# A change to a kernel

A Trainium2 kernel in Tile. Each change is traced through the code before it is run; then its result is given, and at the end why.

## The inputs

From the reference program:

~~~python
D_MODEL = 1024
BATCH = 1
SEQ = 512
DEPTH = 2
MEM_LEN = 256
BRANCH_WIDTH = D_MODEL // 2
N_BRANCH = 4
RWKV_HEAD_DIM = 64
RWKV_HEADS = BRANCH_WIDTH // RWKV_HEAD_DIM
RWKV_LORA = 64
RWKV_GN_EPS = 64e-5
MLA_NOPE = 64
MLA_ROPE = 32
MLA_V = 64
MLA_HEADS = BRANCH_WIDTH // MLA_V
MLA_Q_LORA = 3 * D_MODEL // 8
MLA_KV_LORA = D_MODEL // 4
ROPE_THETA = 10000.0
Q_BLOCK = 128
CONV_KERNEL = 31
XATTN_HEADS = 4
XATTN_HEAD_DIM = BRANCH_WIDTH // XATTN_HEADS
DEEPNORM_ALPHA = (2.0 * DEPTH) ** 0.25
DEEPNORM_BETA = (8.0 * DEPTH) ** -0.25
LN_EPS = 1e-5
RMS_EPS = 1e-6
MASK_VALUE = -1e30
RWKV_SHIFT_COLS = 3 * BRANCH_WIDTH + 2 * RWKV_LORA
SPLIT_SIZES = (
    RWKV_SHIFT_COLS, BRANCH_WIDTH,
    MLA_Q_LORA, MLA_KV_LORA, MLA_ROPE, BRANCH_WIDTH,
    2 * BRANCH_WIDTH, BRANCH_WIDTH,
    BRANCH_WIDTH, BRANCH_WIDTH,
    N_BRANCH * D_MODEL,
)
SPLIT_POINTS = tuple(int(s) for s in np.cumsum(SPLIT_SIZES)[:-1])
IN_COLS = int(sum(SPLIT_SIZES))
~~~

The reference program's inputs, by name, type and shape:

~~~text
x: float32 [1, 512, 1024]
mem: float32 [1, 256, 1024]
positions: int32 [1, 512]
w_in: float32 [2, 1024, 10016]
b_gate: float32 [2, 4, 1024]
rwkv_mu: float32 [2, 1664]
rwkv_w0: float32 [2, 512]
rwkv_w2: float32 [2, 64, 512]
rwkv_a0: float32 [2, 512]
rwkv_a2: float32 [2, 64, 512]
rwkv_k_k: float32 [2, 512]
rwkv_k_a: float32 [2, 512]
rwkv_r_k: float32 [2, 8, 64]
rwkv_lnx_g: float32 [2, 512]
rwkv_lnx_b: float32 [2, 512]
mla_q_norm: float32 [2, 384]
mla_w_uq: float32 [2, 384, 768]
mla_kv_norm: float32 [2, 256]
mla_w_ukv: float32 [2, 256, 1024]
conv_w: float32 [2, 31, 512]
conv_b: float32 [2, 512]
conv_ln_g: float32 [2, 512]
conv_ln_b: float32 [2, 512]
xattn_w_mem_kv: float32 [2, 1024, 1024]
w_o_branch: float32 [2, 4, 512, 1024]
w_out: float32 [2, 1024, 1024]
ln_g: float32 [2, 1024]
ln_b: float32 [2, 1024]
~~~

## The kernel

This version passes the check below. Parts that the changes do not touch are left out, as marked.

~~~python
import math
from contextlib import ExitStack
import numpy as np
import concourse.bass as bass
import concourse.tile as tile
from concourse import mybir
from concourse._compat import with_exitstack
F32 = mybir.dt.float32
F32R = mybir.dt.float32r
BF16 = mybir.dt.bfloat16
F16 = mybir.dt.float16
I32 = mybir.dt.int32
U8 = mybir.dt.uint8
AF = mybir.ActivationFunctionType
ALU = mybir.AluOpType
AX = mybir.AxisListType
PSUM = bass.MemoryType.PSUM
DRAM = bass.MemoryType.DRAM
LAYERS = 2
SEQ = 512
DM = 1024
U_SLOTS = 32
ORDER = ["z0", "m0", "m1", "z2", "m2", "m4", "z3", "m3", "m5"]
LOOK = 4
GATHER = 3000.0
WR = 2
WH = 6
WS = 3
SPARE = 1024.0
RECENT = 12000.0
ALPHA = (2.0 * LAYERS) ** 0.25
KAPPA = 0.5 * math.exp(-0.5)
GN_EPS = 64e-5
LN_EPS = 1e-5
# ... lines 35 to 58 left out
class Plan:
# ... lines 60 to 62 left out
        if a == b:
            return cls.SAME.get(a, 0.0)
        return 220.0 if b == "PE" else 185.0 if a == "PE" else 130.0 if a else 0.0
    def __init__(self, keep):
        self.keep = keep
        self.clk = {"PE": 0.0, "ACT": 0.0, "DVE": 0.0, "POOL": 0.0}
        self.t = self.queue = self.wires = 0.0
        self.cut, self.cuts, self.tiled = (128, 128), 0, -1e9
        self.tasks = []
# ... lines 72 to 77 stand in the diff
            t, e = self.done.get(n, (0.0, eng))
            s = max(s, t + self.lat(e, eng))
        return s
# ... lines 81 to 88 stand in the diff
        self.end(eng, t, outs, ins)
        self.t = max(self.t, t)
    def shape(self, k, m, quick=False):
        if (k, m) != self.cut:
            self.clk["PE"] += 98.0 if self.cut != (128, 128) or (k, m) != (128, 128) else 0.0
            if (k, m) == (128, 128) and not quick:
                self.clk["PE"] += 108.0
            self.cut = k, m
            self.cuts += 1
            self.tiled = self.clk["PE"]
    def dma(self, size, outs, ins):
        t = max(self.queue, self.start("DMA", [n for n in outs if self.done.get(n, ("", ""))[1] != "DMA"], ins)) + 475.0
        self.queue = t
        self.wires = max(self.wires, t + 650.0) + size / 360.0
        self.end("DMA", self.wires + 900.0, outs, ins)
    def slot(self, key, bufs, name):
        q = self.slots.setdefault(key, [])
        q.append(name)
        if len(q) > bufs:
            self.done[name] = (self.seen.get(q.pop(0), 0.0), "")
    def spawn(self, gen, t=None):
        self.tasks.append([self.t if t is None else t, gen, None])
    def _step(self, task):
        self.t = task[0]
        try:
            cond = next(task[1])
        except StopIteration:
            self.tasks.remove(task)
# ... lines 117 to 120 left out
    def run(self, stream):
        blocked, over, last = None, False, 0.0
        while True:
            now = self.now()
            for task in self.tasks:
                if callable(task[2]) and task[2]():
                    task[0], task[2] = max(task[0], now), None
                elif task[2] == "slack":
                    task[0] = max(task[0], self.clk["DVE"])
            if self.cut != (128, 128):
                last = now
            wait = last + GATHER if self.cut == (128, 128) and not over else 0.0
            due = min((x for x in self.tasks if not callable(x[2])),
                      key=lambda x: max(x[0], wait) if x[2] == "small" else x[0], default=None)
            at = due and (max(due[0], wait) if due[2] == "small" else due[0])
            if blocked == "pe" or callable(blocked) and blocked() or isinstance(blocked, float) and blocked <= now:
                blocked = None
            if due is not None and at <= now:
                self._step(due)
            elif blocked is None and not over:
                self.t = now
                try:
                    blocked = next(stream)
                except StopIteration:
                    over = True
            else:
                times = [due[0]] if due is not None else []
                if isinstance(blocked, float):
                    times.append(blocked)
                if times:
                    last = 0.0
                    self.clk["PE"] = max(now, min(times))
                elif over and not self.tasks:
                    return
                else:
                    raise RuntimeError("nothing can go on")
    def when(self, *aps):
        return max(self.done.get(a.tensor.name, (0.0, ""))[0] for a in aps) + self.lat("", "PE")
    def due(self, *aps):
        self.t = max(self.t, *(self.done.get(a.tensor.name, (0.0, ""))[0] for a in aps))
    def now(self):
        return self.clk["PE"]
def _names(*aps):
    return [a.tensor.name for a in aps if hasattr(a, "tensor")]
class Engine:
    def __init__(self, plan, eng, key):
        self.plan, self.eng, self.key = plan, eng, key
    def __getattr__(self, name):
        f = getattr(self.eng, name)
        def call(*a, **k):
# ... lines 171 to 173 left out
            for d in (o if name in ("activation", "copy") or self.key == "POOL" else i).shape[1:]:
                n *= d
            if self.key == "ACT":
                c = (65 if isinstance(k.get("scale", 0.0), (int, float)) else 270) + 0.83 * n
            elif self.key == "POOL":
                c = 200 + 167 * n if k.get("op") == ALU.pow else 250 + 1.6 * n
            elif name == "scalar_tensor_tensor":
                c = 100 + 1.07 * n
            elif name in ("tensor_scalar", "tensor_copy"):
# ... lines 183 to 186 left out
            outs = _names(o, k.get("accum_out"))
            self.plan.op(self.key, c, outs, [x for x in _names(*args) if x not in outs])
            return self.plan.keep(f(*a, **k))
        return call
class Space:
    def __init__(self, plan, pool, bufs):
        self.plan, self.pool, self.bufs, self.live = plan, pool, bufs, 0
    def take(self, shape, name, n=1, how="pe"):
        while self.live > self.bufs - n:
            yield lambda: self.live <= self.bufs - n
        self.live += n
        ts = [self.tile(shape, F32, "ps", name + "x" * i) for i in range(n)]
        self.plan.due(*ts)
        yield how
        return ts
    def free(self, n=1):
        self.live -= n
    def tile(self, shape, dt, tag, name, bufs=None):
# ... lines 205 to 212 stand in the diff
    def MM(o, lhsT, rhs, start, stop, four=False):
        n = 1
        for d in rhs.shape[1:]:
            n *= d
        k, m = lhsT.shape[0], lhsT.shape[-1]
        plan.shape(64 if k <= 64 else 128, 64 if m <= 64 else 128, lhsT.dtype == F16)
        if max(k, m) <= 64:
            c = max(0.42 * n + 1.0, 29.0) if four else max(0.83 * n + 12.0, 59.0)
        elif rhs.dtype != F32 or n < 16:
            c = max(0.4167 * n + 13.0, 109.0) * (2 if rhs.dtype == F32 else 1)
        elif m <= 64:
# ... lines 224 to 227 left out
        plan.keep(nc.tensor.matmul(o, lhsT, rhs, start=start, stop=stop))
    def TR(o, i):
        plan.shape(128, 128)
        plan.op("PE", 109.0, _names(o), _names(i))
        plan.keep(nc.tensor.transpose(o, i, ident))
    def DMA(o, i, name=None):
        n = 512
        for d in o.shape[1:]:
            n *= d
        plan.dma(n, [name] if name else _names(o), _names(i))
        plan.keep(nc.sync.dma_start(o, i))
    def pool(bufs, **k):
        return Space(plan, ctx.enter_context(tc.tile_pool(bufs=bufs, **k)), bufs)
# ... lines 241 to 247 stand in the diff
    pa = pool(2, name="pa", space=PSUM)
    pg = Space(plan, None, 0)
    bank = [None, 0]
    def banks(bufs):
        if bank[0]:
            bank[0].close()
        bank[0] = ExitStack()
        bank[1] += 1
        pg.pool = bank[0].enter_context(tc.tile_pool(name=f"pg{bank[1]}", bufs=bufs, space=PSUM, reuse_waits="tile"))
# ... lines 257 to 263 stand in the diff
    def dump(name, ap):
        if dbg and name in dbg:
            DMA(dbg[name], ap)
    cst = cp.tile([128, NCST], F32, tag="cst", name="cst")
    def cc(n):
        return cst[:, CCOL[n][0]:CCOL[n][1]]
    ident, bones2 = cc("ident"), cc("bones2")
    reset = cp.tile([128, 256], BF16, tag="reset", name="reset")
    lvm = cp.tile([128, 3, 64], U8, tag="lvm", name="lvm")
# ... lines 273 to 286 left out
    def constants():
        DMA(cst, A["cst"])
        t = u("lvm32", 192, I32)
        DMA(t, A["lvm"])
        once = u("once")
        DMA(once, A["once"])
        pi = cp.tile([128, 4], I32, tag="pos", name="pos")
        DMA(pi, A["pos"])
# ... lines 295 to 303 left out
    def params(l):
        prm = cp.tile([128, NP], F32, tag="prm", name=f"prm{l}", bufs=2)
        DMA(prm, A["prm"][l])
# ... lines 307 to 311 left out
        hp = cp.tile([128, 8], F32, tag="hprm", name=f"hprm{l}", bufs=2)
        V.tensor_scalar(out=hp, in0=prm[:, g:g + 8], scalar1=0.5, scalar2=None, op0=ALU.mult)
        om = cp.tile([128, 17], F32, tag="om", name=f"om{l}", bufs=2)
        V.tensor_scalar(out=om[:, 0:13], in0=prm[:, 0:13], scalar1=-1.0, scalar2=1.0, op0=ALU.mult, op1=ALU.add)
        ka = PCOL["k_a"]
        V.tensor_scalar(out=om[:, 13:17], in0=prm[:, ka:ka + 4], scalar1=-1.0, scalar2=1.0, op0=ALU.mult, op1=ALU.add)
# ... lines 318 to 321 left out
    def rotary(pi, invf):
# ... lines 323 to 330 left out
        V.tensor_scalar(out=n, in0=ang, scalar1=1.0 / (2.0 * math.pi), scalar2=magic, op0=ALU.mult, op1=ALU.add)
        V.tensor_scalar(out=n, in0=n, scalar1=magic, scalar2=None, op0=ALU.subtract)
        rest = 2.0 * math.pi
        for p in (6.0, 0.28125, 15.0 / 8192.0, 27.0 / 2 ** 18, None):
            piece = rest if p is None else p
            rest -= piece
            V.scalar_tensor_tensor(out=ang, in0=n, scalar=-piece, in1=ang, op0=ALU.mult, op1=ALU.add)
            yield
        V.tensor_scalar(out=ang, in0=ang, scalar1=3.1415925, scalar2=-3.1415925, op0=ALU.min, op1=ALU.max)
        S.activation(sin.rearrange("p a b -> p (a b)"), ang, AF.Sin)
        V.scalar_tensor_tensor(out=n, in0=ang, scalar=-1.0, in1=ang, op0=ALU.mult, op1=ALU.max)
        V.tensor_scalar(out=n, in0=n, scalar1=-1.0, scalar2=math.pi / 2, op0=ALU.mult, op1=ALU.add)
        S.activation(cos.rearrange("p a b -> p (a b)"), n, AF.Sin)
        angles.append(True)
    def split(dst_h, dst_l, src):
# ... lines 346 to 352 stand in the diff
        raw = wp.tile([128, 1024], F32, tag="wr", name=name, bufs=WR)[:, 0:cols]
        DMA(raw, src)
        ws = [[] for _ in parts]
        def run():
            e = 0
            for i, (w, c) in enumerate(zip(ws, parts)):
                if last:
                    h, lo = (u(f"{name}{n}{i}", 512, F32R) for n in "hl")
                else:
                    while wlive["hl"] == WH:
                        yield lambda: wlive["hl"] < WH
                    wlive["hl"] += 1
                    h = wp.tile([128, 512], F32R, tag="wh", name=f"{name}h{i}")[:, 0:c]
                    lo = wp.tile([128, 512], F32R, tag="wl", name=f"{name}l{i}")[:, 0:c]
# ... lines 367 to 377 stand in the diff
        return ws
    def free(n=1):
        wlive["hl"] -= n
    def mm3(o, lh, ll, rh, rl, first, last):
        MM(o, lh, rl, start=first, stop=False)
        MM(o, lh, rh, start=False, stop=False)
        MM(o, ll, rh, start=False, stop=last)
    def part(xs, k):
        while len(xs) <= k:
# ... lines 387 to 409 stand in the diff
            if k % 4 == 3:
                free()
            if k < 7:
                yield
        return ps
    def wide(get, ps, lhs, wait=None):
        for k in range(8):
            h, lo = yield from get()
            if wait:
                yield from wait(k)
            for b in range(len(ps)):
                xh, xl = lhs(k, b)
                mm3(ps[b], xh, xl, h, lo, k == 0, k == 7)
# ... lines 423 to 425 left out
    def narrow(get, cols, blocks, name, lhs, after):
        wb = []
        for b in range(blocks):
            ps = pp.tile([128, cols], F32, tag="pp", name=f"{name}{b}")
            for k in range(8):
                if len(wb) <= k // 2:
                    wb.append((yield from get()))
                h, lo = wb[k // 2]
                c = slice(cols * (k % 2), cols * (k % 2) + cols)
                xh, xl = lhs(k, b)
                mm3(ps, xh, xl, h[:, c], lo[:, c], k == 0, k == 7)
# ... lines 437 to 441 left out
    def rstd_of(dst, src, scale, eps):
        n = src.shape[-1]
        if isinstance(scale, float):
            G.tensor_scalar(out=dst, in0=src, scalar1=scale, scalar2=eps, op0=ALU.mult, op1=ALU.add)
        else:
            G.tensor_tensor(out=dst, in0=src, in1=scale, op=ALU.mult)
            G.tensor_scalar(out=dst, in0=dst, scalar1=1.0, scalar2=eps, op0=ALU.mult, op1=ALU.add)
# ... lines 449 to 454 left out
    TOK = [A["xtok"]] + [None] * LAYERS
    phase = [None]
    def open_phase(name):
        phase[0] = ExitStack()
        return Space(plan, phase[0].enter_context(tc.tile_pool(name=name, bufs=1, reuse_waits="tile")), 1)
    def close_phase():
        phase[0].close()
    def memory_items(l):
        ms = []
        res = {}
        def load(pool):
            raws = []
            for i in range(4):
                raws.append(u(f"mr{i}_{l}"))
                DMA(raws[i], A["memT"][:, 512 * i:512 * i + 512])
            hl = [[pool(f"mem{n}{i}_{l}") for n in "hl"] for i in range(4)]
            for x in "kv":
                res[x] = [[u(f"{x}m{n}{i}_{l}", 512, F32R) for n in "hl"] for i in range(2)]
            for i, (h, lo) in enumerate(hl):
                plan.due(raws[i])
                yield
                yield from split(h, lo, raws[i])
                for b in range(2):
                    c = slice(256 * b, 256 * b + 256)
                    ms.append((h[:, c], lo[:, c]))
        def keep(x, i, b, ps):
            h, lo = (y[:, 256 * b:256 * b + 256] for y in res[x][i])
            return split(h, lo, ps)
# ... lines 483 to 488 left out
        def vpart(b):
            def after(i, ps):
                yield from keep("v", i, b, ps)
                if b == i == 1:
                    MEM[l] = (res["k"], res["v"])
# ... lines 494 to 497 left out
        its = [([(A["w_mk"][l, h], (512, 512))], keys(h)) for h in range(4)]
        its += [([(A["w_mv"][l, b, kh], (512, 512)) for kh in range(2)], vpart(b)) for b in range(2)]
        return load, its, lambda: len(ms) == 8
    def half_copy(l, k, src):
        if k % 4:
            return ()
        x = xp.tile([128, 512], F16, tag="xs", name=f"xs{k}_{l}", bufs=2)
        S.activation(x, src, AF.Copy, scale=1.0 / SPARE)
        return (x,)
    def layer_items(l):
        items = []
        L = {}
# ... lines 510 to 517 left out
        def item(blocks, run, ready=None, picked=None, soon=None):
            items.append((blocks, run, ready, picked, soon))
        def ch_item(i, name, after, ready=None, picked=None):
# ... lines 521 to 524 left out
            item([(A["w_ch"][l, i], (512, 512), False, True)], run, ready, picked)
        picked, adds = [0] * 4, [0] * 8
        if l == 0:
            x0 = [u(f"x0{k}") for k in range(8)]
            DMA(x0[0], A["xT"][:, 0, :])
        def begin(get):
            if l == 0:
                def loads():
                    for k in range(1, 8):
# ... lines 534 to 536 left out
                        DMA(x0[k], A["xT"][:, k, :])
                        yield
                plan.spawn(loads())
                def splits():
                    for k in range(8):
# ... lines 542 to 544 left out
                        lo = xp.tile([128, 512], F32R, tag="xl", name=f"xl{k}_0")
                        yield from split(h, lo, x0[k])
                        X[0].append((h, lo, *half_copy(0, k, x0[k])))
# ... lines 548 to 556 left out
        def begin_rwkv(get):
# ... lines 558 to 565 left out
            raws = [u(f"raw{x}" + t_) for x in "wa"]
            for h in range(2):
                for half in HALF:
                    DMA(raws[h][half], A["w2a2"][l, HALF[h]])
# ... lines 570 to 575 left out
        def mix(i, ps, dst):
            S.activation(dst, ps, AF.Copy, scale=PRM[l][2][:, i:i + 1])
            V.scalar_tensor_tensor(out=dst[:, 1:512], in0=ps[:, 0:511], scalar=pr("mu", i), in1=dst[:, 1:512], op0=ALU.mult, op1=ALU.add)
# ... lines 579 to 588 left out
        def rk2(tag, name, shape, bufs=1):
            return L["rp"].tile([128] + shape, F32, tag=tag, name=name, bufs=bufs)
# ... lines 591 to 595 left out
        def rwkv_unit(j, hf, r, k, v):
# ... lines 597 to 602 left out
            def rt(name, tag=None, dt=F32, bufs=1):
                return L["rp"].tile([128, 256], dt, tag=tag or name, name=name + t, bufs=bufs)
# ... lines 605 to 609 left out
            for i, (h, lo, x) in enumerate(L["lora"]):
                MM(z[:, i, :], h[:, jc], x[:, cs], start=True, stop=False)
                MM(z[:, i, :], lo[:, jc], x[:, cs], start=False, stop=True)
            yield
            th, ta = rt("th"), rt("ta")
            S.activation(th, z[:, 0, :], AF.Tanh, scale=0.5, bias=hp("w0", j))
            S.activation(ta, z[:, 1, :], AF.Tanh, scale=0.5, bias=hp("a0", j))
            pa.free()
            V.tensor_scalar(out=th, in0=th, scalar1=1.0, scalar2=KAPPA, op0=ALU.add, op1=ALU.mult)
            yield
            cum = rt("cum")
            V.tensor_tensor_scan(out=cum, data0=reset, data1=th, initial=0.0, op0=ALU.mult, op1=ALU.add)
            kk, sq = rt("kk"), rt("sq")
            S.activation(sq, kr, AF.Square, scale=pr("k_k", j))
            S.activation(kk, kr, AF.Copy, scale=pr("k_k", j))
            yield
            D = dpads[un % 3]
            S.activation(D[:, :, 1:65], q3(cum), AF.Exp, scale=-1.0)
# ... lines 628 to 766 left out
            def pairs(x, i):
# ... lines 768 to 863 left out
                    s1 = sp.tile([128, 64], F32, tag="S", name=f"S{c}" + t, bufs=6)
# ... lines 865 to 912 left out
        def rkv_items(j):
            rkv = {}
            def take(n, i):
                def after(ps):
# ... lines 917 to 919 left out
                    if n == "v":
                        def both():
# ... lines 922 to 1045 left out
        def m(name, cols, tag, bufs, p=128, dt=F32):
# ... lines 1047 to 1052 left out
        def lat_item(nb):
            def run(get):
# ... lines 1055 to 1058 left out
                    ps = [pp.tile([128, 336], F32, tag="pp", name=f"pl{nb}{i}" + t_) for i in range(2)] + ps
                for k in range(8):
                    h, lo = yield from get()
# ... lines 1062 to 1068 left out
                if nb == 0:
# ... lines 1070 to 1076 left out
                    L["kT"] = [tuple(m(f"kT{n}{i}" + t_, 512, f"kT{n}{i}", 1, 96, F32R) for n in "hl") for i in range(4)]
# ... lines 1078 to 1091 left out
            item([(A["w_lat"][l, nb, i], (336, 336)) for i in range(4)], run)
        def key_rotary():
# ... lines 1094 to 1103 left out
            kr = [sp.tile([32, 512], F32R, tag="mt", name=f"kr{n}" + t_) for n in "hl"]
# ... lines 1105 to 1113 left out
        def latents():
# ... lines 1115 to 1130 left out
            for i in range(5):
# ... lines 1132 to 1139 left out
                h, lo = u(f"lth{i}" + t_, 512, F32R), u(f"ltl{i}" + t_, 512, F32R)
                S.activation(h, ps, AF.Copy, scale=g)
                V.scalar_tensor_tensor(out=lo, in0=ps, scalar=g, in1=h.bitcast(F32), op0=ALU.mult, op1=ALU.subtract)
                pa.free()
                latT.append((h, lo))
        ymla = []
        L["pe"] = L["pairs"] = L["jobs"] = L["turn"] = 0
        qpe, vtok = [], []
        def token_blocks(get, ks, name, cols, after):
            w = []
            for tb in range(4):
                tk = slice(128 * tb, 128 * tb + 128)
                if tb % (512 // cols) == 0:
                    ps = pp.tile([128, 512], F32, tag="pp", name=f"{name}{tb}" + t_)
                o = ps[:, cols * tb % 512:cols * tb % 512 + cols]
                for i, k in enumerate(ks):
                    if tb == 0:
                        w.append((yield from get()))
# ... lines 1158 to 1161 left out
                if cols * (tb + 1) % 512 == 0:
                    after(tb, ps)
        def latent_items():
            def pe(get):
                qp = [m(f"qp{i}" + t_, 512, "qp", 2).rearrange("p (a d) -> p a d", a=2) for i in range(2)]
                def after(tb, ps):
                    S.activation(qp[tb // 2], ps.rearrange("p (a d) -> p a d", a=2), AF.Copy, scale=MSCALE)
# ... lines 1169 to 1171 left out
            item([(A["w_qp"][l], (256, 256, 256))], pe, lambda: len(latT) == 5)
# ... lines 1173 to 1175 left out
            item([(A["w_v"][l], (512, 512))], values, lambda: len(latT) == 5)
            for hh in range(4):
                pair_item(hh)
        def query_rotary(qp):
# ... lines 1180 to 1187 left out
            for g in range(2):
# ... lines 1189 to 1194 left out
                t = [u(f"qr{n}{g}" + t_, 512, F32R) for n in "hl"]
                yield from split(*t, ps)
                pa.free()
                qpe.append(t)
        def pair_item(hh):
# ... lines 1200 to 1212 left out
                    ps = pp.tile([128, 512], F32, tag="pp", name=f"p{n}{hh}" + t_)
# ... lines 1214 to 1220 left out
            item([(A["w_qk"][l, hh], (384, 256))], run,
                 lambda: len(latT) == 5 and len(qpe) > hh // 2 and len(vtok) == 4 and (hh == 0 or MEM[l] is not None) and L["pairs"] >= hh - 1)
        def heads(T, ps, n, s, there):
            parts = [u(f"x{n}{x}" + t_, 512, F32R) for x in "hl"]
            S.activation(parts[0], ps, AF.Copy, scale=s)
# ... lines 1226 to 1228 left out
            for i, x in enumerate(parts):
                for h in range(2):
                    y = T[h][i]
                    DMA(y[0:64].bitcast(F32), x[HALF[h]].bitcast(F32), f"{n}{i}{h}" + y.tensor.name)
                    there.append(f"{n}{i}{h}" + y.tensor.name)
        def pair(hh, qT, kT, there):
# ... lines 1235 to 1239 left out
            for i in range(4):
                both = [None, None]
                for h in range(2):
# ... lines 1243 to 1245 left out
                    plan.spawn(mla_block(hh, h, i, (qT[h], kT[h]), mo, both, left))
                    yield
            L["turn"] += 1
        def mla_block(hh, h, i, T, mo, both, left):
# ... lines 1250 to 1273 left out
            both[h] = PT
            L["jobs"] -= 1
            if both[1 - h] is None:
                return
            yield "small"
            for kb in range(i + 1):
                for half, x in zip(range(2), both):
                    MM(mo[HALF[half], dg], vtok[kb][:, 128 * hh + 64 * half:128 * hh + 64 * half + 64], x[:, 128 * kb:128 * kb + 128], start=kb == 0, stop=kb == i)
            left[0] -= 1
            if left[0] == 0:
                L["pairs"] += 1
                yield
                yo = u(f"mo{hh}" + t_)
                S.copy(yo, mo)
                pg.free()
                ymla.append(yo)
                if len(ymla) == 4:
                    close_phase()
                    L["mla"] = True
# ... lines 1293 to 1299 stand in the diff
                    t = sp.tile([128, 512], F32, tag="tg", name=f"t{name}{i}" + t_)
                    S.activation(t, ps, AF.Tanh, scale=0.5)
                    g = u(f"{name}{i}" + t_)
                    V.scalar_tensor_tensor(out=g, in0=t, scalar=1.0, in1=ps, op0=ALU.add, op1=ALU.mult)
                    def fin():
                        yield lambda: ready(i)
                        y = ys[i]
                        op(i, y, g)
                        if i == 0:
# ... lines 1309 to 1311 left out
                        h, lo = u(f"y{name}{i}h" + t_, 512, F32R), u(f"y{name}{i}l" + t_, 512, F32R)
                        yield
                        yield from split(h, lo, y)
                        res[i] = (h, lo)
                    plan.spawn(fin())
                def count():
                    picked[n] += 1
                ch_item(base + i, f"{name}{i}", after, lambda i=i: ready(i) or n == 0 and added[2] == 8, count)
        def fin(d, h, lo):
            yield from split(h, lo, merged[d])
            merged[d] = (h, lo)
        def merge_items(n, ys):
            for d2 in range(4):
                def gate(get, d):
                    ps = yield from project(get, X[l], f"m{n}{d}" + t_)
                    t = sp.tile([128, 512], F32, tag="tg", name=f"tm{n}{d}" + t_)
                    S.activation(t, ps, AF.Tanh, scale=0.5, bias=hp("b_gate", 8 * n + d))
                    yield
                    return t
                def run(get, d2=d2):
                    wo, ts = [], []
                    for b in range(2):
                        d = 2 * d2 + b
                        while len(ts) <= (1 if d2 == 0 and n != 3 else b):
                            ts.append((yield from gate(get, 2 * d2 + len(ts))))
# ... lines 1337 to 1339 left out
                        while not all(y is not None for y in ys):
                            yield lambda: all(y is not None for y in ys)
                        yield plan.when(*[y[1] for y in ys])
                        wh, wl = wo[b]
                        ps = pp.tile([128, 512], F32, tag="pp", name=f"po{n}{d}" + t_)
# ... lines 1345 to 1350 left out
                        if merged[d] is None:
                            mg = u(f"merged{d}" + t_)
                            merged[d] = mg
                            V.scalar_tensor_tensor(out=mg, in0=t, scalar=1.0, in1=ps, op0=ALU.add, op1=ALU.mult)
                        else:
                            mt = sp.tile([128, 512], F32, tag="mt", name=f"mt{n}{d}" + t_)
                            V.scalar_tensor_tensor(out=mt, in0=t, scalar=1.0, in1=ps, op0=ALU.add, op1=ALU.mult)
                            V.tensor_tensor(out=merged[d], in0=merged[d], in1=mt, op=ALU.add)
                        yield
                        adds[d] += 1
                        added[n] += 1
                        if adds[d] == 4:
                            h, lo = u(f"mg{d}h" + t_, 512, F32R), u(f"mg{d}l" + t_, 512, F32R)
                            plan.spawn(fin(d, h, lo))
                blocks = [(A["w_ch"][l, CH_M + 8 * n + 2 * d2], (512, 512), False, True), (A["w_o"][l, n, d2], (512, 512)), (A["w_ch"][l, CH_M + 8 * n + 2 * d2 + 1], (512, 512), False, True)]
                if d2 == 0 and n != 3:
                    blocks = [blocks[0], blocks[2], blocks[1]]
                item(blocks, run, lambda: all(y is not None for y in ys), None, lambda: picked[n] == 4)
# ... lines 1369 to 1372 left out
        def bias(i, y, g):
            V.scalar_tensor_tensor(out=y, in0=y, scalar=pr("lnx_b", i), in1=g, op0=ALU.add, op1=ALU.mult)
        Y = [[None] * 4 for _ in range(4)]
        E = {}
        def end_items():
            zn = 4 if l + 1 == LAYERS else 2
            zw = 1024 // zn
            def cut(xs, i):
                return xs[zw * i // 512][:, zw * i % 512:zw * i % 512 + zw]
            def start(get):
# ... lines 1383 to 1390 left out
                def affine(ll):
                    res = []
                    for n in ("ln_g", "ln_b"):
                        for i in range(2):
                            b = ep.tile([128, 512], F32, tag=f"{n}{i}{ll}", name=f"{n}{i}_{ll}" + t_)
                            DMA(b, A[n][ll, 512 * i:512 * i + 512].unsqueeze(0).to_broadcast([128, 512]))
                            res.append(b)
                    return res
                E["y"] = [0] * 4
                if l:
                    ab = affine(l - 1)
                    def residual():
                        for i in range(zn):
                            for tb in range(4):
                                z, g, b = E["z"][tb][i], cut(ab[:2], i), cut(ab[2:], i)
# ... lines 1406 to 1408 left out
                                V.tensor_tensor(out=z, in0=z, in1=b, op=ALU.add)
# ... lines 1410 to 1412 left out
                else:
                    def residual():
                        for i in range(zn):
                            for tb in range(4):
                                z = E["z"][tb][i]
                                S.activation(z, z, AF.Copy, scale=4.0 * ALPHA)
# ... lines 1419 to 1434 left out
            def last_item():
                def run(get):
                    wb = []
                    for tb in range(4):
                        for c in (slice(0, 256), slice(256, 512)) if tb == 3 else (slice(0, 512),):
                            ps = pp.tile([128, 512], F32, tag="pp", name=f"pz1{tb}{c.start}" + t_)[:, c]
                            for k in range(8):
                                if len(wb) <= k:
                                    wb.append((yield from get()))
                                h, lo = wb[k]
                                mm3(ps, *(x[:, 128 * tb:128 * tb + 128] for x in merged[k]), h[:, c], lo[:, c], k == 0, k == 7)
# ... lines 1446 to 1448 left out
                item([(A["w_out"][l, 1, i], (512, 512), i > 0) for i in range(4)], run)
            def out_after(tb, ps, col):
                w = min(ps.shape[1], zw)
                for c in range(col, col + ps.shape[1], w):
# ... lines 1453 to 1456 left out
                    V.tensor_tensor(out=zs, in0=zs, in1=ps[:, c - col:c - col + w], op=ALU.add)
                    if c == 0:
                        E["bs"].append(st(f"lbs{tb}" + t_, 24))
# ... lines 1460 to 1467 left out
            def out_item(half):
                def there(k):
                    while not isinstance(merged[k], tuple):
                        yield lambda: isinstance(merged[k], tuple)
                    yield plan.when(merged[k][1])
# ... lines 1473 to 1481 left out
                item([(A["w_out"][l, half, i], (512, 512)) for i in range(4)], run)
            def quarter_item(cb):
# ... lines 1484 to 1486 left out
                item([(A["w_out"][l, 1, 2 * cb - 4 + i], (512, 512)) for i in range(2)], run)
# ... lines 1488 to 1497 left out
            def norm(tb):
# ... lines 1499 to 1506 left out
                if last:
                    for i in (3, 1, 2):
                        S.activation(z[tb][i], z[tb][i], AF.Identity, scale=rs, bias=nb)
                    y, g, b = z[tb][0], cut(E["ab"][:2], 0), cut(E["ab"][2:], 0)
                    V.scalar_tensor_tensor(out=y, in0=y, scalar=mv[:, 0:1], in1=g, op0=ALU.subtract, op1=ALU.mult)
                    V.scalar_tensor_tensor(out=y, in0=y, scalar=rs, in1=b, op0=ALU.mult, op1=ALU.add)
                    plan.spawn(store(tb, 0))
                    for i, eng in ((3, G), (1, V), (2, V)):
                        y, g, b = z[tb][i], cut(E["ab"][:2], i), cut(E["ab"][2:], i)
                        eng.tensor_tensor(out=y, in0=y, in1=g, op=ALU.mult)
                        eng.tensor_tensor(out=y, in0=y, in1=b, op=ALU.add)
# ... lines 1518 to 1523 left out
                S.activation(z[tb][0], z[tb][0], AF.Identity, scale=rs, bias=nb)
                V.tensor_scalar(out=z[tb][1], in0=z[tb][1], scalar1=mv[:, 0:1], scalar2=rs, op0=ALU.subtract, op1=ALU.mult)
                plan.spawn(save(tb), plan.when(*z[tb]))
# ... lines 1527 to 1529 left out
                for k in range(8):
# ... lines 1531 to 1538 left out
                    lo = xp.tile([128, 512], F32R, tag="xl", name=f"xl{k}_{l + 1}")
                    S.activation(f, ps, AF.Identity, scale=pr("ln_g", k), bias=pr("ln_b", k))
                    pa.free()
                    S.copy(h, f)
                    V.tensor_tensor(out=lo, in0=f, in1=h.bitcast(F32), op=ALU.subtract)
                    X[l + 1].append((h, lo, *half_copy(l + 1, k, f)))
# ... lines 1545 to 1569 left out
        for h in range(4):
            ch_item(CH_XQ + h, f"xq{h}", xq(h), lambda h=h: MEM[l] is not None and (h < 2 or ymem[h - 2] is not None))
# ... lines 1572 to 1575 left out
        gate_items(3, CH_XG, "xg", lambda i: ymem[i] is not None, ymem, Y[3], plain)
# ... lines 1577 to 1585 left out
        return items
    def stream(items):
        items, todo, held, runs = list(items), [], [], []
        count, look = [0], [3]
        def pick():
            for n, (blocks, run, ready, _, _) in enumerate(items):
                if not blocks and ready is None:
# ... lines 1593 to 1595 left out
                if ready is None or ready():
                    return n
            for n, (blocks, run, ready, _, soon) in enumerate(items):
# ... lines 1599 to 1601 left out
        def prefetch():
            while len(held) < look[0] + (0 if items else 2) and wlive["raw"] < WR:
                if not todo:
                    n = pick()
                    if n is None:
                        return
                    blocks, run, _, picked, _ = items.pop(n)
# ... lines 1609 to 1611 left out
                    runs.append(run)
                    if not blocks:
                        continue
                held.extend(weights(f"w{count[0]}", *todo.pop(0)))
                count[0] += 1
        def get():
            while not held:
                prefetch()
                if not held:
                    yield lambda: wlive["raw"] < WR
# ... lines 1622 to 1627 stand in the diff
        while items or runs:
            prefetch()
            if not runs:
                yield lambda: wlive["raw"] < WR and pick() is not None
                continue
            for cond in runs[0](get):
                prefetch()
                yield cond
            runs.pop(0)
            look[0] = LOOK
    plan.run(stream([it for l in range(LAYERS) for it in layer_items(l)]))
    bank[0].close()
def _pk(a):
    k, n = a.shape
# ... lines 1642 to 1644 left out
def _constants():
    c = {}
    r = np.arange(64)
    c["ident"] = np.eye(128, dtype=np.float32)
    bones = np.kron(np.eye(2, dtype=np.float32), np.ones((64, 64), np.float32))
    c["bones2"] = np.kron(np.eye(2, dtype=np.float32), np.ones((64, 1), np.float32))
    reset = np.broadcast_to((np.arange(256) % 64 != 0).astype(np.float32), (128, 256))
    c["invf"] = np.broadcast_to((10000.0 ** (-np.arange(0, 32, 2, dtype=np.float64) / 32)).astype(np.float32), (128, 16))
# ... lines 1653 to 1660 left out
    c["id2"] = two(np.eye(64, dtype=np.float32))
# ... lines 1662 to 1664 left out
    cst = np.concatenate([np.ascontiguousarray(c[n], dtype=np.float32) for n, _ in _CPARTS], 1)
    lvm = np.concatenate([two(low), two(high), two(half)], 1).astype(np.int32)
    return cst, lvm, np.concatenate([bones, causal, reset], 1).astype(np.float32)
def layout(x, mem, positions, w_in, b_gate, rwkv_mu, rwkv_w0, rwkv_w2, rwkv_a0, rwkv_a2, rwkv_k_k, rwkv_k_a,
           rwkv_r_k, rwkv_lnx_g, rwkv_lnx_b, mla_q_norm, mla_w_uq, mla_kv_norm, mla_w_ukv, conv_w, conv_b,
           conv_ln_g, conv_ln_b, xattn_w_mem_kv, w_o_branch, w_out, ln_g, ln_b):
    L = LAYERS
    a = {}
    a["xT"] = _pk(x[0].T)
    a["xtok"] = x[0].reshape(4, 128, DM).transpose(1, 0, 2)
# ... lines 1675 to 1682 left out
    def tiles(w, cols, kk):
        k, n = w.shape
        t = w.reshape(k // (128 * kk), kk, 128, n // cols, cols)
        return t.transpose(3, 0, 2, 1, 4).reshape(n // cols, k // (128 * kk), 128, kk * cols)
# ... lines 1687 to 1689 left out
    heads = lambda w: w.reshape(L, w.shape[1], -1)
# ... lines 1691 to 1701 left out
    for l in range(L):
# ... lines 1703 to 1711 left out
        prm.append(np.concatenate([p[n] for n, _ in _PARTS], 1))
    a["prm"] = np.stack(prm)
    a["ln_g"], a["ln_b"] = ln_g, ln_b
    return {n: np.ascontiguousarray(v) for n, v in a.items()}
def kernel(**inputs):
    import concourse.bacc as _bacc
    from concourse.bass_utils import run_bass_kernel_spmd as _run
    arrays = layout(**{n: np.asarray(v) for n, v in inputs.items()})
    nc = _bacc.Bacc("TRN2", target_bir_lowering=False, num_devices=1)
    aps = {n: nc.dram_tensor(f"in_{n}_dram", a.shape, mybir.dt.from_np(a.dtype), kind="ExternalInput").ap()
           for n, a in arrays.items()}
    out = nc.dram_tensor("out_0_dram", (SEQ, DM), F32, kind="ExternalOutput").ap()
    with tile.TileContext(nc) as tc:
        trunk_kernel(tc, aps, out.rearrange("(b p) d -> p b d", p=128))
    r = _run(nc, [{f"in_{n}_dram": a for n, a in arrays.items()}], core_ids=[0])
    return r.results[0]["out_0_dram"].reshape(1, SEQ, DM)
~~~

## The check

Each version is built for the chip and then run in the instruction-level simulator with its race detector on. The run must end, and the outputs must be finite and agree with the reference within bounds. A version can fail by a data race, a semaphore race, a deadlock, NaN or inf, wrong values, a read of memory that it has not written, or a refusal by the build. The simulator fills memory that was never written with NaN and refuses most reads of bytes that still belong to an earlier tile. Tile gives a tile its slot at its first write; tiles of one tag take their slots in the order in which the code first writes them, while other ready work may be reordered; a deadlock over slots is found when the kernel is built. The race detector takes semaphore waits and drains, with what follows from them, as order. Queue order serves between TensorE's matmuls and transposes, except in the row-tile case below; on another engine it does not order a compute instruction's write after an earlier compute instruction's read, whatever the distance. It also counts as data races, when nothing orders them, two engines on one PSUM bank and 32-partition quadrant, reads included; two matmuls from different row tiles of one tiling mode into one bank and quadrant; and two Pool instructions in which different Q7 cores both read or both write the same 16 partitions, the cores being counted from each operand's start partition. A wait on an engine's compute instruction covers its earlier compute instructions. Most reads of SBUF or PSUM bytes last written under another tensor's name are refused, padding included.

## Change 1, to the kernel above

~~~diff
--- before.py
+++ after.py
@@ -72,6 +72,7 @@
         self.done = {}
         self.seen = {}
         self.slots = {}
+        self.count, self.watch = 0, {}
     def start(self, eng, outs, ins):
         s = self.clk.get(eng, 0.0)
         for n in outs + ins:
@@ -81,8 +82,13 @@
     def end(self, eng, t, outs, ins):
         for n in outs:
             self.done[n] = (t, eng)
+        self.count += 1
         for n in outs + ins:
             self.seen[n] = max(t, self.seen.get(n, 0.0))
+            if n in self.watch:
+                if not self.watch[n][1] and n in outs:
+                    self.watch[n][0] = self.count
+                self.watch[n][1] = self.count
     def op(self, eng, cost, outs, ins):
         t = self.start(eng, outs, ins) + cost
         self.clk[eng] = t
@@ -205,8 +211,29 @@
         t = self.pool.tile(shape, dt, tag=tag, name=name, **({} if bufs is None else {"bufs": bufs}))
         self.plan.slot((id(self.pool), tag), bufs or self.bufs, t.tensor.name)
         return t
+class Planned(Exception):
+    pass
+def places(nc, A):
+    log = {}
+    scratch = type(nc)("TRN2", target_bir_lowering=False, num_devices=1)
+    ins = {n: scratch.dram_tensor(f"plan_{n}", a.shape, a.dtype, kind="ExternalInput").ap() for n, a in A.items()}
+    out = scratch.dram_tensor("plan_out", (SEQ, DM), F32, kind="ExternalOutput").ap()
+    try:
+        with tile.TileContext(scratch) as tc:
+            build(tc, ins, out.rearrange("(b p) d -> p b d", p=128), log, None)
+            raise Planned
+    except Planned:
+        pass
+    ends, res = [-1] * U_SLOTS, {}
+    for name, (start, end) in sorted(log.items(), key=lambda x: x[1][0]):
+        n = min(range(U_SLOTS), key=lambda i: ends[i])
+        assert ends[n] < start, (name, start, sum(e >= start for e in ends))
+        res[name], ends[n] = n, end
+    return res
+def trunk_kernel(tc, A, out):
+    build(tc, A, out, {}, places(tc.nc, A))
 @with_exitstack
-def trunk_kernel(ctx: ExitStack, tc: tile.TileContext, A, out, dbg=None):
+def build(ctx: ExitStack, tc: tile.TileContext, A, out, log, slots, dbg=None):
     nc = tc.nc
     plan = Plan(tc.keep_in_program_order)
     V, S, G = Engine(plan, nc.vector, "DVE"), Engine(plan, nc.scalar, "ACT"), Engine(plan, nc.gpsimd, "POOL")
@@ -241,7 +268,7 @@
     cp = pool(1, name="cp")
     xp = pool(8, name="xp")
     wp = pool(WH, name="wp")
-    up = ctx.enter_context(tc.tile_pool(name="up", bufs=U_SLOTS))
+    up = ctx.enter_context(tc.tile_pool(name="up", bufs=1 if slots else U_SLOTS))
     sp = pool(2, name="sp")
     dp = ctx.enter_context(tc.tile_pool(name="dp", bufs=1, space=DRAM))
     pp = pool(2, name="pp", space=PSUM)
@@ -257,7 +284,9 @@
         pg.bufs = bufs
     banks(4)
     def u(name, cols=512, dt=F32, p=128):
-        return up.tile([p, cols], dt, tag="u", name=name)
+        t = up.tile([p, cols], dt, tag=f"u{slots[name]}" if slots else "u", name=name)
+        log[name] = plan.watch[t.tensor.name] = [plan.count, 0]
+        return t
     def st(name, cols, bufs=8, dt=F32):
         bufs = 6 if cols in (6, 24) else bufs
         return sp.tile([128, cols], dt, tag=f"st{cols}", name=name, bufs=bufs)
@@ -346,7 +375,8 @@
         S.copy(dst_h, src)
         yield
         V.tensor_tensor(out=dst_l, in0=src, in1=dst_h.bitcast(F32), op=ALU.subtract)
-    wlive = {"raw": 0, "hl": 0, "ws": 0}
+    wlive = {"raw": 0, "hl": 0}
+    both = set()
     def weights(name, src, parts, last=False, spare=False):
         wlive["raw"] += 1
         cols = sum(parts)
@@ -367,11 +397,8 @@
                 yield from split(h, lo, raw[:, e:e + c])
                 e += c
                 w.extend((h, lo))
-                if spare and plan.now() - plan.tiled < RECENT and wlive["ws"] < WS:
-                    wlive["ws"] += 1
-                    s = wp.tile([128, 128], F16, tag="ws", name=f"{name}s{i}", bufs=WS)
-                    S.activation(s, lo.bitcast(F32)[:, 0:128], AF.Copy, scale=SPARE)
-                    w.append(s)
+                if spare:
+                    both.add(lo.tensor.name)
                 yield
             wlive["raw"] -= 1
         plan.spawn(run(), plan.done[raw.tensor.name][0])
@@ -387,23 +414,33 @@
             yield lambda: len(xs) > k
         if plan.when(*xs[k][1:]) > plan.now():
             yield plan.when(*xs[k][1:])
+    spares = {}
+    def narrow_low(w):
+        if len(w) == 2 and w[1].tensor.name in both and plan.now() - plan.tiled < RECENT:
+            both.remove(w[1].tensor.name)
+            s = wp.tile([128, 128], F16, tag="ws", name="ws" + w[1].tensor.name, bufs=WS)
+            S.activation(s, w[1].bitcast(F32)[:, 0:128], AF.Copy, scale=SPARE)
+            spares[w[1].tensor.name] = s
     def project(get, xs, name, cols=512):
         yield from part(xs, 0)
         ps = pp.tile([128, cols], F32, tag="pp", name="ps_" + name)
-        first = True
+        spare, first = None, True
         for k in range(8):
             if k % 4 == 0:
-                h, lo, *rest = yield from get()
-                spare = rest[0] if rest else None
+                h, lo = yield from get()
+                spare = spares.pop(lo.tensor.name, None)
             c = slice(128 * (k % 4), 128 * (k % 4) + 128)
             yield from part(xs, k)
             ops = [(h[:, c], xs[k][1]), (h[:, c], xs[k][0])]
-            if k % 4 or not rest:
+            if k % 4 or spare is None:
                 ops.append((lo[:, c], xs[k][0]))
-            if spare is not None and (plan.cut != (128, 128) or k % 4 == 3):
-                ops.insert(0, (spare, xs[k - k % 4][2]))
-                spare = None
-                wlive["ws"] -= 1
+            if spare is not None:
+                if plan.cut != (128, 128) and plan.when(spare) <= plan.now():
+                    ops.insert(0, (spare, xs[k - k % 4][2]))
+                    spare = None
+                elif k % 4 == 3:
+                    ops.append((lo[:, 0:128], xs[k - 3][0]))
+                    spare = None
             for n, (a, b) in enumerate(ops):
                 MM(ps, a, b, start=first, stop=k == 7 and n == len(ops) - 1)
                 first = False
@@ -1293,7 +1330,7 @@
         merged = [None] * 8
         added = [0] * 4
         def turn(n):
-            return n == 3 or added[{1: 3, 2: 1, 0: 2}[n]] >= 6
+            return n == 3 or added[{1: 3, 2: 1, 0: 2}[n]] >= (7 if n == 1 else 6)
         def gate_items(n, base, name, ready, ys, res, op):
             for i in range(4):
                 def after(ps, i=i):
@@ -1622,6 +1659,9 @@
             if not held[0]:
                 yield lambda: held[0]
             w = held.pop(0)
+            narrow_low(w)
+            if held:
+                narrow_low(held[0])
             prefetch()
             yield plan.when(*w)
             return w
~~~

### Trace

1. The diff, hunk by hunk.
   - `Plan.__init__` adds `count` and `watch`.
   - `Plan.end` numbers each planned operation and keeps, per watched tensor, a first-write and a last-access number.
   - `Planned`, `places`, a new `trunk_kernel` and `build` give two passes: a scratch pass that fills `log`, then the real one with `slots`.
   - Pool `up` goes from one tag `u` of 32 buffers to tags `u0`..`u31` of one buffer each.
   - `u` picks the tag and registers the tile.
   - `weights` no longer makes the F16 tile `ws`; it puts the name of `lo` in `both`.
   - `narrow_low` makes `ws` later, and `project` takes it from `spares`.
   - `turn(1)` needs `added[3] >= 7` instead of 6.
   - `get` calls `narrow_low` for the popped block and the next one.

2. Scratch pass. `type(nc)("TRN2", target_bir_lowering=False, num_devices=1)` has the same arguments as `_bacc.Bacc(...)` in `kernel`. The inputs are redeclared with `a.shape, a.dtype`. `build(tc, ins, ..., log, None)` fills its leading `ctx` from `@with_exitstack`, so its pools close on return, before `raise Planned`. The exception leaves the inner context and is caught outside it. How that context's exit treats an exception is not printed; nothing shown makes it fatal. The call `trunk_kernel(tc, aps, out...)` fits the three parameters.

3. Does the second pass emit the same order as the first? The order comes from `Plan`, whose clocks depend on operations, sizes and names. `u` never calls `plan.slot`, in either version, so tags of `up` do not enter the clocks. DRAM names differ (`plan_...` against `in_..._dram`), but an input is never in `outs`, so it has no `done` entry under either name. `both` and `spares` are used by membership and key only, so set iteration order plays no part. `id(self.pool)` is a key in `slots`; if the id of a closed pool came back, an old name's `seen` time would be used, which lies in the past of the clock and could hardly move anything. The orders agree as far as the printed lines go.

4. Is a slot reused too early? `end` increments `count` before storing it. Take tile X, last read by operation 100, and tile Y, first written by operation 100: `ends[n] < start` is 100 < 100, false, so they get different tags. If Y is first written by 101, it may follow X in one tag. A first write by a DMA recorded under an alias name would leave `start` at the earlier `tile()` count, which only lengthens the interval. A tile never accessed stays `[count, 0]`, which is harmless.

5. Can 32 one-buffer tags deadlock? Within one tag, intervals are disjoint in emission order and sorted by start. Each successor's first write therefore comes after every access to its predecessor in the program. A wait for release points backwards only, and instructions pass through `plan.keep`, which is `tc.keep_in_program_order`. No cycle follows. Example: a tag holding intervals 40–90, 95–300 and 310–700 is first written in that order, which matches first-write slot assignment even if `u()` was called earlier.

6. Does `assert ends[n] < start` fire? Choosing the slot with the smallest end always succeeds when at most 32 intervals overlap. The number of overlaps cannot be formed, because many `u` calls stand in left-out lines. The passing version had the same limit of 32 at first write, but the new `turn` and `ws` timing shift the order. This stays a residual risk, with nothing printed that breaks it.

7. Name uniqueness matters, since `log[name]` is overwritten by a second tile of one name. Visible names carry an index and a layer suffix: `mr{i}_{l}`, `mg{d}h` + `t_`, `x0{k}` under `l == 0`, `lvm32` and `once` in a single function, and `w{count}h{i}` from the running `count[0]`. No repeat is visible.

8. Space. Thirty-two slots of at most 512 × 4 = 2048 bytes per partition make 64 KiB, the old total at most. `ws` keeps `bufs=WS`, 3 × 256 bytes. No growth.

9. `ws` production. `w.extend((h, lo))` and `both.add(lo.tensor.name)` have no yield between them, so a block seen with length 2 already has its name. `narrow_low(held[0])` on an empty list stops at `len(w) == 2`. `both.remove` makes the copy single. `S.activation(s, w[1].bitcast(F32)[:, 0:128], ...)` reads bytes that the V subtraction in `split` wrote under the same tensor. It is an SBUF to SBUF copy on ScalarE, legal with F16 output, and Tile adds the wait.

10. How many `ws` tiles live at once? At `get` for block 0 of a projection, s0 is made and possibly s1 for `held[0]`. Block 0's last use of s0 is emitted at k = 3 at the latest, before `get` at k = 4, where s1 is current and s2 may be made. Thus two live, under three buffers. In merge items the next block may be `w_o`, which is not in `both`. A release wait for s3 on s0 points to earlier matmuls. Does a name linger in `spares`? Only blocks flagged with the fourth tuple field enter `both`; the printed flagged blocks are `w_ch`, the gates among them reaching `project` visibly, and `project` pops by name.

11. `project` sums by hand.
   - No spare: k = 0 has `spare is None`, so the low product is appended; three products for each k.
   - Spare ready and `plan.cut` tiled at k = 0: ops are (spare, xs[0][2]), (h, xl), (h, xh). The low part of k = 0 comes from `lo*1024` times `x/1024`, so the scale is 1.
   - Tiled only at k = 2: `xs[2 - 2][2]` is xs[0][2], inserted once, then `spare = None`.
   - Never tiled: at k = 3 the `elif` appends `(lo[:, 0:128], xs[0][0])`, the exact F32R product.
   - k = 4 fetches the next spare; k = 7 uses xs[4], for which `half_copy` makes the F16 tile because 4 % 4 = 0.
   
   Every low product appears exactly once.

12. Flags. `start=first` goes to the first operation emitted, even when the F16 one is inserted in front. `stop` uses `len(ops) - 1` after insertion and append. One group per `ps` therefore keeps one opening matmul, as the Trainium skill's PSUM page asks. `free()` follows the operation loop, so `lo[:, 0:128]` at k = 3 is read before block release. An unused spare is written and never read, which is not a fault.

13. `wlive["ws"]` is removed from the dictionary. Its printed uses are all removed too; the left-out lines cannot be searched. The nested `both` lists in `pair` and `mla_block` are locals and do not shadow the set in `weights` or `narrow_low`.

14. `turn(1)` with 7. `added[3]` rises by one per output row, to 8 over four merge items of two. The value 7 is reached inside the fourth item, in its `b = 0` half. Does branch 3 need branch 1? `turn(3)` is always true, and its inputs `Y[3]` come from `xg`. The chain 3, 1, 2, 0 follows `{1: 3, 2: 1, 0: 2}`, with no loop. If `pick` finds nothing, `stream` goes on with `runs[0]`, so `added[3]` still grows.

15. Weighing. Ordering stays with Tile, the sums are complete and the slot plan is consistent with emission order. The riskiest new access is the first write into a reused `u{n}` slot, closed by `assert ends[n] < start` together with program order. Left open are the overlap count and the inner context's exit, which could show as a refusal at build. The forecast is a pass.

Verdict before the run: it passes the check (chance of passing: 84 in 100).

### Result

The version deadlocked.

~~~text
DeadlockException: Deadlock detected!
Tile xqh_0_2006 (needed by I-2008, InstActivation from kernel.py::195) is waiting for a slot of tag 'u23' of pool 'up' (bufs=1); all of that tag's slots are held by xP11_0_1940.
Tile ps_mg0_0_2020 (needed by I-2032, InstMatmult from kernel.py::255) is waiting for a slot of tag 'pp' of pool 'pp' (bufs=2); all of that tag's slots are held by pk2_0_2002, pq2_0_1988.
If the tiles on a line above must be live at the same time, raise bufs= for their tag or give some of them another tag.
  line 1764, in kernel: with tile.TileContext(nc) as tc:
~~~

## Trying a fix

The activation I-2008 needs xqh_0_2006, whose tag u23 is held by xP11_0_1940; pq2_0_1988 and pk2_0_2002 then stay, and ps_mg0_0_2020 cannot enter pp. In `heads`, `u(f"x{n}{x}" + t_, 512, F32R)` gives xqh_0, a name without `hh`. The pool-pp names pq2 and pk2 place this call at pair 2, so four pairs likely share it. The change's `log[name] = ...` lets each later tile replace the earlier interval, and `slots[name]` puts all of them in one tag, checked for the last interval only. The assert never saw pair 2's overlap with xP11_0. Each tile, not each name, needs its interval and tag. Counting repeats inside `u` serves every caller, hidden ones too; renaming in `heads` would mend one.

~~~diff
--- before.py
+++ after.py
@@ -285,6 +285,7 @@
     banks(4)
     def u(name, cols=512, dt=F32, p=128):
-        t = up.tile([p, cols], dt, tag=f"u{slots[name]}" if slots else "u", name=name)
-        log[name] = plan.watch[t.tensor.name] = [plan.count, 0]
+        key = name, sum(k[0] == name for k in log)
+        t = up.tile([p, cols], dt, tag=f"u{slots[key]}" if slots else "u", name=name)
+        log[key] = plan.watch[t.tensor.name] = [plan.count, 0]
         return t
     def st(name, cols, bufs=8, dt=F32):
~~~

Both passes count repeats of a name alike, so every tile finds its own interval and tag, and tiles sharing a tag are disjoint in emission order. The watch is keyed by the tensor name, which carries a number such as 2006 and so separates repeats. Space stays at 32 slots. The new risk is the assert: intervals formerly overwritten now count, and more than 32 may overlap. The earlier kernel kept within 32, which makes a pass likely. Chance of passing: 82 in 100.

The patched version passed the check.

The run confirms that a key per allocation clears the deadlock, and that the assert holds with all intervals logged, so 32 slots suffice. The patch cures the fault, though it was not run on a chip. It adds no order beyond the placement and keeps every part of the change. That four pairs share the name, and what keeps `xP11_0_1940` live, rest partly on left-out lines. No other printed place shows the slip.

## Why change 1 failed

The deciding rule is in the code: a dictionary keeps one value per key, while `places` is sound only if it sees one interval for every allocation. Before the change the tiles of `u` shared tag `u` with 32 buffers, Tile gave each its slot at its first write, and the name passed to `u` was only a label, so a repeated name did no harm.

On a chip. The build stops while the instructions are being ordered, so no program exists and nothing reaches a chip.

The trace in hindsight. Step 7 went wrong. It rightly saw that "`log[name]` is overwritten by a second tile of one name", then closed with "No repeat is visible". The printed line in `heads` was not tested: `f"p{n}{hh}" + t_` in `pair_item` carries `hh`, while the parts in `heads` carry only `n`, `x` and the layer.

Step 5 then fell with it, because "intervals are disjoint in emission order" held only for logged intervals. Step 15 repeated the error by closing the riskiest access with the assert, which never saw the lost ones.

Step 6 left the overlap count open. In the failing version the assert ran over a table without the lost intervals; in the patched version it ran over all of them and did not fire, so at most 32 overlap there.

To carry over. When a change turns tile names from labels into keys of a placement table, check that no two allocations can give the same name, whether in a loop or in repeated calls, or key the table by the allocation. An assert over the table covers only entries that were not overwritten.
